# A change to a kernel

A Trainium2 kernel in Tile. Each change is traced through the code before it is run; then its result is given, and at the end why.

## The inputs

From the reference program:

~~~python
D_MODEL = 1024
BATCH = 1
SEQ = 1024
DEPTH = 1
N_ATT_HEADS = 4
ATT_DK = 64
ATT_DV = 2 * ATT_DK
ATT_QK_W = N_ATT_HEADS * 2 * ATT_DK
ATT_V_W = N_ATT_HEADS * ATT_DV
Q_BLOCK = 128
CHUNK = 128
SGU_GROUPS = 4
SGU_GROUP_DIM = 128
SGU_W = SGU_GROUPS * SGU_GROUP_DIM
IN_W = 2 * ATT_QK_W + ATT_V_W + 2 * SGU_W
BRANCH_W = ATT_V_W + SGU_W
N_EXPERTS = 16
CAP_FACTOR = 2
D_FF_EXPERT = 2048
EPS = 1e-6
kernel_name = "hybrid_diffattn_sgu_ec_moe_encoder"
_drawn_inputs = setup_inputs
def setup_inputs(seed: int = 0) -> dict:
    key = jax.random.key(seed)
    ks = jax.random.split(key, 24)
    f32 = jnp.float32
    L, D = DEPTH, D_MODEL
    nrm = lambda k, shape, scale: jax.random.normal(k, shape, f32) * scale
    return {
        "x": jax.random.normal(ks[0], (BATCH, SEQ, D), f32),
        "norm_mix_g": 1.0 + nrm(ks[1], (L, D), 0.02),
        "w_in": nrm(ks[2], (L, D, IN_W), D ** -0.5),
        "w_gate": nrm(ks[3], (L, D, 2 * D), D ** -0.5),
        "b_gate": nrm(ks[4], (L, 2 * D), 0.02),
        "lam_q1": nrm(ks[5], (L, ATT_DK), 0.1),
        "lam_k1": nrm(ks[6], (L, ATT_DK), 0.1),
        "lam_q2": nrm(ks[7], (L, ATT_DK), 0.1),
        "lam_k2": nrm(ks[8], (L, ATT_DK), 0.1),
        "subln_g": 1.0 + nrm(ks[9], (L, ATT_DV), 0.02),
        "sgu_ln_g": 1.0 + nrm(ks[10], (L, SGU_W), 0.02),
        "sgu_ln_b": nrm(ks[11], (L, SGU_W), 0.02),
        "sgu_w": nrm(ks[12], (L, SGU_GROUPS, CHUNK, CHUNK), CHUNK ** -0.5),
        "sgu_b": 1.0 + nrm(ks[13], (L, SGU_GROUPS, CHUNK), 0.02),
        "w_branch": nrm(ks[14], (L, BRANCH_W, D), (BRANCH_W // 2) ** -0.5),
        "w_out": nrm(ks[15], (L, D, D), D ** -0.5),
        "norm_ffn_g": 1.0 + nrm(ks[16], (L, D), 0.02),
        "w_router": nrm(ks[17], (L, D, N_EXPERTS), D ** -0.5),
        "w_e_gate": nrm(ks[18], (L, N_EXPERTS, D, D_FF_EXPERT), D ** -0.5),
        "w_e_up": nrm(ks[19], (L, N_EXPERTS, D, D_FF_EXPERT), D ** -0.5),
        "w_e_down": nrm(ks[20], (L, N_EXPERTS, D_FF_EXPERT, D), D_FF_EXPERT ** -0.5),
        "final_norm_g": 1.0 + nrm(ks[21], (D,), 0.02),
    }
def setup_inputs(seed=0):
    import zlib
    import numpy as np
    out = dict(_drawn_inputs(seed))
    spreads = {}
    factors = {'b_gate': 8.0,
     'lam_q1': 8.0,
     'lam_k2': 3.091,
     'subln_g': 5.011,
     'sgu_ln_g': 6.726,
     'sgu_ln_b': 7.367,
     'sgu_b': 7.644,
     'norm_ffn_g': 4.49,
     'final_norm_g': 2.749}
    for name, (base, spread) in spreads.items():
        noise = np.random.default_rng([zlib.crc32(name.encode()), seed]).standard_normal(out[name].shape)
        drawn = base * np.exp(spread * noise) if base else spread * noise
        out[name] = __import__('jax').numpy.asarray(drawn.astype(out[name].dtype))
    for name, factor in factors.items():
        out[name] = (out[name] * factor).astype(out[name].dtype)
    return out
~~~

## The kernel

This version passes the check below.

~~~python
import math
from contextlib import ExitStack
import concourse.bass as bass
import concourse.tile as tile
from concourse import mybir
from concourse._compat import with_exitstack
F32 = mybir.dt.float32
F32R = mybir.dt.float32r
BF = mybir.dt.bfloat16
I32 = mybir.dt.int32
AF = mybir.ActivationFunctionType
OP = mybir.AluOpType
AX = mybir.AxisListType
S, D = 1024, 1024
H = 4
E, CAP = 16, 128
EPS = 1e-6
LAMBDA_INIT = 0.2
NSLOT = 30
NEXTRA = 16
POOLC = 512
PU, PS_, PG, PV, PQK, PBS, PBA, PO = 0, 4, 8, 24, 28, 36, 40, 44
NPRE = 52
def slope(h):
    return 2.0 ** (-8.0 * (h + 1) / H)
def f32(ap):
    return ap.bitcast(F32)
@with_exitstack
def block_kernel(ctx, tc, x, wpre, wexp, cols, rows, sguw, out):
    nc = tc.nc
    ctx.enter_context(tc.manual_schedule())
    cst = ctx.enter_context(tc.tile_pool(name="cst", bufs=1))
    big = ctx.enter_context(tc.tile_pool(name="big", bufs=1))
    sml = ctx.enter_context(tc.tile_pool(name="sml", bufs=2))
    ext = ExitStack()
    extra = {"pool": ext.enter_context(tc.tile_pool(name="ext0", bufs=1))}
    psp = ctx.enter_context(tc.tile_pool(name="psp", bufs=1, space=bass.MemoryType.PSUM))
    drm = ctx.enter_context(tc.tile_pool(name="drm", bufs=1, space=bass.MemoryType.DRAM))
    def slot(shape, dt, name):
        return big.tile(shape, dt, name=name, tag="s", bufs=NSLOT)
    def slot2(shape, dt, name):
        return extra["pool"].tile(shape, dt, name=name, tag="s2", bufs=NEXTRA)
    def pbig(name, shape=(128, 1024)):
        return psp.tile(list(shape), F32, name=name, tag="P", bufs=3)
    def psml(name, shape=(128, 512)):
        return psp.tile(list(shape), F32, name=name, tag="t", bufs=2)
    mm = nc.tensor.matmul
    raw, hi, lo = {}, {}, {}
    state = {"load": 0, "split": 0, "live2": 0}
    where = {0: False, 1: False}
    NPIECE = NPRE + E * 48
    order, place = [], {}
    for j in range(E * 4 + 1):
        if j < E * 4:
            place["gu", j] = NPRE + len(order)
            order += [j * 12 + k for k in range(8)]
        if j > 0:
            place["down", j - 1] = NPRE + len(order)
            order += [(j - 1) * 12 + 8 + k for k in range(4)]
    def load(i):
        in2 = i >= NPRE and state["live2"] < NEXTRA
        state["live2"] += in2
        where[i] = in2
        t = (slot2 if in2 else slot)([128, 1024], F32, "raw")
        src = wpre[i] if i < NPRE else wexp[order[i - NPRE]]
        nc.sync.dma_start(t, src)
        raw[i] = t
    def split(i):
        h = slot([128, 1024], F32R, "whi")
        l = slot([128, 1024], F32R, "wlo")
        r = raw.pop(i)
        nc.scalar.activation(h, r, AF.Copy)
        nc.vector.tensor_sub(l, r, f32(h))
        hi[i], lo[i] = h, l
        state["live2"] -= where.pop(i)
    def advance(i, sa, ra, end=NPIECE):
        while state["load"] <= min(i + ra, end - 1):
            load(state["load"])
            state["load"] += 1
        while state["split"] <= min(i + sa, end - 1):
            split(state["split"])
            state["split"] += 1
    def stream(i, sa, room):
        while state["split"] <= min(i + sa, NPIECE - 1):
            if state["load"] == state["split"]:
                load(state["load"])
                state["load"] += 1
            split(state["split"])
            state["split"] += 1
        while state["load"] < NPIECE and state["load"] - state["split"] + 2 * (state["split"] - i) < room:
            load(state["load"])
            state["load"] += 1
    def take(i):
        return hi.pop(i), lo.pop(i)
    colt = cst.tile([128, 33 + 128], F32, name="colt")
    nc.gpsimd.dma_start(colt, cols)
    g_mix, b_gate, g_sub, g_ffn = colt[:, 0:8], colt[:, 8:24], colt[:, 24:25], colt[:, 25:33]
    w_r = colt[:, 33:161].rearrange("p (k e) -> p k e", k=8)
    ramp = cst.tile([128, 128], F32, name="ramp")
    nc.gpsimd.iota(ramp, pattern=[[1, 128]], base=0, channel_multiplier=-1,
                   allow_small_or_imprecise_dtypes=True)
    ident = cst.tile([128, 128], F32, name="ident")
    nc.vector.tensor_scalar(ident, ramp, 0.0, None, op0=OP.is_equal)
    tri = cst.tile([128, 128], BF, name="tri")
    nc.vector.tensor_scalar(tri, ramp, 0.0, None, op0=OP.is_ge)
    ones_b = cst.tile([128, 128], BF, name="ones_b")
    nc.vector.memset(ones_b, 1.0)
    ones_f = cst.tile([128, 128], F32, name="ones_f")
    nc.vector.memset(ones_f, 1.0)
    slots_f = cst.tile([128, 128], F32, name="slots_f")
    nc.gpsimd.iota(slots_f, pattern=[[1, 128]], base=1, channel_multiplier=0,
                   allow_small_or_imprecise_dtypes=True)
    tabs = cst.tile([128, 1920], F32, name="tabs")
    nc.gpsimd.iota(tabs, pattern=[[1, 1920]], base=-896, channel_multiplier=-1,
                   allow_small_or_imprecise_dtypes=True)
    stat = cst.tile([128, 8, 8], F32, name="stat")
    acc_d = drm.tile([S, D], F32, name="acc_d")
    h2_d = drm.tile([S, D], F32, name="h2_d")
    gate_d = drm.tile([16, 128, 1024], F32, name="gate_d")
    stk_d = drm.tile([15, 128, 1024], F32R, name="stk_d")
    def bcast_row(t, lo_, n):
        nc.gpsimd.dma_start(t, bass.AP(tensor=rows.tensor, offset=rows.offset + lo_, ap=[[0, 128], [1, n]]))
    def rstd_of(dst, ssq, n, eng=None):
        nc.vector.tensor_scalar(dst, ssq, 1.0 / n, EPS, op0=OP.mult, op1=OP.add)
        nc.vector.reciprocal(dst, dst)
        nc.scalar.activation(dst, dst, AF.Sqrt)
    xt = []
    for t in range(8):
        v = slot([128, 1024], F32, "x")
        nc.sync.dma_start(v, x[t * 128:(t + 1) * 128, :])
        xt.append(v)
        if t == 3:
            load(0)
            load(1)
            state["load"] = 2
    hT = [(slot2([128, 1024], F32R, "hTh"), slot2([128, 1024], F32R, "hTl")) for _ in range(8)]
    def norm_x(n):
        for t in range(4 * n, 4 * n + 4):
            j = slot([128, 1024], F32, "junk")
            nc.scalar.activation(j, xt[t], AF.Square, accum_out=stat[:, 0, t:t + 1])
            rstd_of(stat[:, 1, t:t + 1], stat[:, 0, t:t + 1], D)
            nc.vector.tensor_scalar(xt[t], xt[t], stat[:, 1, t:t + 1], None, op0=OP.mult)
    def turn_x(n):
        for k in range(8):
            p = psml("pT") if k % 2 else pbig("pTb", (128, 512))
            for j in range(4):
                nc.tensor.transpose(p[:, j * 128:(j + 1) * 128], xt[4 * n + j][:, k * 128:(k + 1) * 128], ident)
            h_, l_ = hT[k][0][:, n * 512:(n + 1) * 512], hT[k][1][:, n * 512:(n + 1) * 512]
            nc.scalar.activation(h_, p, AF.Copy, scale=g_mix[:, k:k + 1])
            nc.vector.scalar_tensor_tensor(l_, p, g_mix[:, k:k + 1], f32(h_), op0=OP.mult, op1=OP.subtract)
    def gemm_t(p, w, rh, halves=(0, 1), cut=lambda w, k: w[:, k * 128:(k + 1) * 128], nk=8):
        wh, wl = w
        for ns in (halves if isinstance(halves[0], tuple) else (halves,)):
            for k in range(nk):
                rhh, rhl = rh[k]
                for a, b, first, last in ((wh, rhh, k == 0, False), (wh, rhl, False, False),
                                          (wl, rhh, False, k == nk - 1)):
                    for n in ns:
                        mm(p[:, n * 512:(n + 1) * 512], cut(a, k), b[:, n * 512:(n + 1) * 512],
                           start=first, stop=last)
    def gemm_n(p, lhs, ws):
        for k in range(8):
            lh, ll = lhs(k)
            wh, wl = ws[k // 2]
            wh, wl = wh[:, (k % 2) * 512:(k % 2 + 1) * 512], wl[:, (k % 2) * 512:(k % 2 + 1) * 512]
            mm(p, lh, wh, start=(k == 0), stop=False)
            mm(p, lh, wl, start=False, stop=False)
            mm(p, ll, wh, start=False, stop=(k == 7))
    SA, RA = 2, 5
    norm_x(0)
    turn_x(0)
    advance(PU, 1, 1)
    w0, w1 = take(PU), take(PU + 1)
    pu0, pu1 = pbig("pu"), pbig("pu")
    gemm_t(pu0, w0, hT, halves=(0,))
    norm_x(1)
    gemm_t(pu1, w1, hT, halves=(0,))
    turn_x(1)
    lng = slot([128, 2, 512], F32, "lng")
    bcast_row(lng, 0, 1024)
    sgub = slot([128, 768], F32, "sgub")
    bcast_row(sgub, 1024, 768)
    swt = slot([128, 4, 128], F32, "swt")
    nc.gpsimd.dma_start(swt, sguw)
    uT = []
    for b in range(4):
        if b < 2:
            p = (pu0, pu1)[b]
            gemm_t(p, (w0, w1)[b], hT, halves=(1,))
        else:
            advance(PU + b, SA, RA)
            p = pbig("pu")
            gemm_t(p, take(PU + b), hT)
        u = slot([128, 1024], F32, "uT")
        nc.scalar.activation(u, p, AF.Gelu)
        uT.append(u)
    xt = w0 = w1 = None
    def col_tok(t):
        return lambda k: (hT[k][0][:, t * 128:(t + 1) * 128], hT[k][1][:, t * 128:(t + 1) * 128])
    advance(PS_, 3, 5)
    ws = [take(PS_ + j) for j in range(4)]
    sn = []
    for tp in range(4):
        p = pbig("psn")
        v = slot([128, 2, 512], F32, "sn")
        for j in range(2):
            t = 2 * tp + j
            gemm_n(p[:, j * 512:(j + 1) * 512], col_tok(t), ws)
            nc.scalar.activation(v[:, j], p[:, j * 512:(j + 1) * 512], AF.Gelu, accum_out=stat[:, 2, t:t + 1])
            nc.vector.tensor_scalar(stat[:, 3, t:t + 1], stat[:, 2, t:t + 1], -1.0 / 512, None, op0=OP.mult)
            nc.vector.tensor_scalar(v[:, j], v[:, j], stat[:, 3, t:t + 1], None, op0=OP.add)
            jk = slot([128, 512], F32, "junk")
            nc.scalar.activation(jk, v[:, j], AF.Square, accum_out=stat[:, 4, t:t + 1])
        sn.append(v)
    ws = None
    rstd_of(stat[:, 5, :], stat[:, 4, :], 512)
    for t in range(8):
        v = sn[t // 2][:, t % 2]
        nc.vector.scalar_tensor_tensor(v, v, stat[:, 5, t:t + 1], lng[:, 0], op0=OP.mult, op1=OP.mult)
        nc.vector.tensor_add(v, v, lng[:, 1])
    nc.scalar.activation(tabs, tabs, AF.Abs)
    nc.scalar.activation(tabs, tabs, AF.Copy, scale=-1.0)
    lam = cst.tile([128, 4], F32, name="lam")
    lj = cst.tile([128, 64], F32, name="lj")
    for j in range(2):
        o = 512 + 128 * j
        nc.vector.scalar_tensor_tensor(lj, sgub[:, o:o + 64], 1.0, sgub[:, o + 64:o + 128], op0=OP.mult,
                                       op1=OP.mult, accum_out=lam[:, j:j + 1])
    def gate_block(b):
        advance(PG + b, SA, RA)
        p = pbig("pg")
        gemm_t(p, take(PG + b), hT)
        g = slot([128, 1024], F32, "gst")
        nc.scalar.activation(g, p, AF.Sigmoid, bias=b_gate[:, b:b + 1])
        nc.gpsimd.dma_start(gate_d[b], g)
    for b in range(2):
        gate_block(b)
    bT = uT
    for g in range(4):
        p = pbig("pz")
        for c in range(8):
            mm(p[:, c * 128:(c + 1) * 128], sn[c // 2][:, c % 2, g * 128:(g + 1) * 128], swt[:, g, :],
               start=True, stop=True)
        z = slot([128, 8, 128], F32, "z")
        nc.vector.tensor_tensor(z, p.rearrange("p (c t) -> p c t", c=8),
                                sgub[:, None, g * 128:(g + 1) * 128].to_broadcast([128, 8, 128]), op=OP.add)
        nc.vector.tensor_mul(uT[g], uT[g], z.rearrange("p c t -> p (c t)"))
    for b in range(2, 16):
        gate_block(b)
    nc.scalar.activation(lam[:, 0:2], lam[:, 0:2], AF.Exp)
    nc.vector.tensor_sub(lam[:, 2:3], lam[:, 1:2], lam[:, 0:1])
    nc.vector.tensor_scalar(lam[:, 2:3], lam[:, 2:3], -LAMBDA_INIT, None, op0=OP.add)
    advance(PV, 3, 5)
    ws = [take(PV + j) for j in range(4)]
    vv = [(slot([128, 8, 128], F32R, "vh"), slot([128, 8, 128], F32R, "vl")) for _ in range(H)]
    for tp in range(4):
        p = pbig("pv")
        for j in range(2):
            gemm_n(p[:, j * 512:(j + 1) * 512], col_tok(2 * tp + j), ws)
        pr = p.rearrange("p (a h d) -> p a h d", a=2, h=H)
        for h, (vh, vl) in enumerate(vv):
            nc.scalar.activation(vh[:, 2 * tp:2 * tp + 2], pr[:, :, h], AF.Copy)
            nc.vector.tensor_sub(vl[:, 2 * tp:2 * tp + 2], pr[:, :, h], f32(vh[:, 2 * tp:2 * tp + 2]))
    ws = None
    stk = {}
    for h in range(H):
        Q = [slot([128, 1024], F32R, f"Q{c}") for c in range(2)]
        K = [slot([128, 1024], F32R, f"K{c}") for c in range(2)]
        LQ = slot([128, 1024], F32R, "LQ")
        LK = slot([128, 1024], F32R, "LK")
        for j, (dst, lw, sc) in enumerate(((Q, LQ, 0.125 / slope(h)), (K, LK, 1.0))):
            advance(PQK + 2 * h + j, 1, 3, PBS)
            p = pbig("pqk")
            gemm_t(p, take(PQK + 2 * h + j), hT)
            for c in range(2):
                r, o = slice(64 * c, 64 * c + 64), slice(64 - 64 * c, 128 - 64 * c)
                nc.scalar.activation(dst[c][r], p[r], AF.Copy, scale=sc)
                nc.vector.scalar_tensor_tensor(lw[r], p[r], sc, f32(dst[c][r]), op0=OP.mult, op1=OP.subtract)
                nc.gpsimd.dma_start(dst[c][o], dst[c][r] if j == 0 else lw[r])
        st = [Q[0], Q[1], K[0], K[1], LQ]
        if h >= 1:
            for j in range(5):
                nc.gpsimd.dma_start(stk_d[(h - 1) * 5 + j], st[j])
        else:
            stk[h] = st
    hT = None
    ext.close()
    att = ExitStack()
    attp = att.enter_context(tc.tile_pool(name="attp", bufs=1))
    oT = []
    steps = [(h, qt) for h in range(H) for qt in range(8)]
    PR, AA, AT, ZZ = {}, {}, {}, {}
    ssq = cst.tile([128, 32], F32, name="ssq")
    zall = cst.tile([128, 2, 32], F32, name="zall")
    def scores(i):
        h, qt = steps[i]
        Q0, Q1, K0, K1, LQ = stk[h]
        PR[i] = []
        for c, (Qc, Kc) in enumerate(((Q0, K0), (Q1, K1))):
            p = pbig("pS")
            r = slice(64 * c, 64 * c + 64)
            qs = slice(qt * 128, qt * 128 + 128)
            for n in range(2):
                ns = slice(n * 512, n * 512 + 512)
                mm(p[:, ns], Qc[:, qs], Kc[:, ns], start=True, stop=False)
                mm(p[:, ns], LQ[r, qs], Kc[r, ns], start=False, stop=True)
            PR[i].append(p)
        if qt == 7:
            stk.pop(h)
    def biasmax(i, c):
        h, qt = steps[i]
        if c == 0:
            ZZ[i] = sml.tile([128, 8], F32, name="zz", bufs=4)
        s = slot([128, 1024], F32, "sc")
        nc.vector.tensor_tensor_reduce(s, PR[i][c], tabs[:, 896 - qt * 128:1920 - qt * 128], -slope(h), 3.0e38,
                                       op0=OP.add, op1=OP.min, accum_out=ZZ[i][:, c:c + 1])
        PR[i][c] = s
    def expo(i, c):
        s = PR[i][c]
        nc.scalar.activation(s, s, AF.Exp, bias=ZZ[i][:, c:c + 1], scale=-1.0, accum_out=zall[:, c, i:i + 1])
    def weight(i):
        zz = ZZ.pop(i)
        p0, p1 = PR.pop(i)
        nc.vector.reciprocal(zz[:, 2:3], zall[:, 1, i:i + 1])
        nc.vector.scalar_tensor_tensor(zz[:, 3:4], zz[:, 2:3], zall[:, 0, i:i + 1], lam[:, 2:3], op0=OP.mult,
                                       op1=OP.mult)
        a, b = slice(0, POOLC), slice(POOLC, 1024)
        nc.gpsimd.tensor_tensor(p1[:, a], p1[:, a], zz[:, 3:4].to_broadcast([128, POOLC]), op=OP.mult)
        nc.gpsimd.tensor_tensor(p0[:, a], p0[:, a], p1[:, a], op=OP.add)
        nc.vector.scalar_tensor_tensor(p0[:, b], p1[:, b], zz[:, 3:4], p0[:, b], op0=OP.mult, op1=OP.add)
        AA[i] = p0
    def turn(i):
        a = AA[i]
        p = pbig("pA", (128, 8, 128))
        for k in range(8):
            nc.tensor.transpose(p[:, k, :], a[:, k * 128:(k + 1) * 128], ident)
        AA[i] = p
    def a_hi(i):
        qt = steps[i][1]
        if qt % 4 == 0:
            AT[0] = attp.tile([128, 8, 512], F32R, name="aTh", bufs=2)
            AT[1] = attp.tile([128, 8, 512], F32R, name="aTl", bufs=2)
        q4 = (qt % 4) * 128
        nc.scalar.activation(AT[0][:, :, q4:q4 + 128], AA[i], AF.Copy)
    def a_lo(i):
        h, qt = steps[i]
        q4 = (qt % 4) * 128
        nc.vector.tensor_sub(AT[1][:, :, q4:q4 + 128], AA.pop(i), f32(AT[0][:, :, q4:q4 + 128]))
        if qt % 4 == 3:
            for part in range(4):
                todo.append((h, qt // 4, AT[0], AT[1], part))
    todo = []
    OA = {}
    def av():
        if not todo:
            return
        h, g, th, tl, part = todo.pop(0)
        if part == 0:
            if g == 0:
                oT.append(slot([128, 1024], F32, "oT"))
            OA[0] = psml("pO")
        p = OA[0]
        vh, vl = vv[h]
        for k in range(2 * part, 2 * part + 2):
            mm(p, vh[:, k, :], th[:, k, :], start=(k == 0), stop=False)
            mm(p, vl[:, k, :], th[:, k, :], start=False, stop=False)
            mm(p, vh[:, k, :], tl[:, k, :], start=False, stop=(k == 7))
        if part == 3:
            nc.scalar.activation(oT[h][:, g * 512:g * 512 + 512], p, AF.Copy)
    n = len(steps)
    for i in range(-1, n + 6):
        if i + 1 < n:
            h, qt = steps[i + 1]
            if h < 3 and qt < 5:
                stk.setdefault(h + 1, []).append(slot([128, 1024], F32R, f"ST{qt}"))
                nc.gpsimd.dma_start(stk[h + 1][qt], stk_d[h * 5 + qt])
            if (h, qt) == (3, 4):
                advance(PBS - 1, 0, 3)
            scores(i + 1)
        if 0 < i <= n:
            turn(i - 1)
            a_hi(i - 1)
        av()
        if i + 1 < n:
            biasmax(i + 1, 0)
            expo(i + 1, 0)
        if 0 <= i < n:
            weight(i)
        if i + 1 < n:
            biasmax(i + 1, 1)
            expo(i + 1, 1)
        if 0 < i <= n:
            a_lo(i - 1)
    vv = None
    att.close()
    moe = ExitStack()
    extra["pool"] = moe.enter_context(tc.tile_pool(name="ext1", bufs=1))
    bhl = []
    for g in range(4):
        bh, bl = slot([128, 1024], F32R, "bh"), slot([128, 1024], F32R, "bl")
        nc.scalar.activation(bh, bT[g], AF.Copy)
        nc.vector.tensor_sub(bl, bT[g], f32(bh))
        bhl.append((bh, bl))
    bT = uT = None
    g_sub8 = cst.tile([128, 1], F32, name="g_sub8")
    nc.vector.tensor_scalar(g_sub8, g_sub, 1.0 - LAMBDA_INIT, None, op0=OP.mult)
    ahl = []
    def sumsq():
        p2 = psml("pq", (128, 32))
        for h in range(H):
            sq = slot([128, 1024], F32, "sq")
            nc.scalar.activation(sq, oT[h], AF.Square)
            for j in range(8):
                mm(p2[:, h * 8 + j:h * 8 + j + 1], sq[:, j * 128:(j + 1) * 128], ones_f[:, 0:1], start=True,
                   stop=True)
        zinv = cst.tile([128, 32], F32, name="zinv")
        nc.vector.reciprocal(zinv, zall[:, 0])
        nc.vector.tensor_tensor(ssq, p2, zinv, op=OP.mult)
        nc.vector.tensor_mul(ssq, ssq, zinv)
        rstd_of(ssq, ssq, 128)
        nc.vector.tensor_mul(ssq, ssq, zinv)
    def subln(h):
        ah, al = slot([128, 1024], F32R, "ah"), slot([128, 1024], F32R, "al")
        sq = slot([128, 1024], F32, "sq")
        p = pbig("pss")
        for j in range(8):
            nc.tensor.transpose(p[:, j * 128:(j + 1) * 128], ssq[:, h * 8 + j:h * 8 + j + 1].to_broadcast([128, 128]),
                                ident)
        nc.vector.scalar_tensor_tensor(sq, oT[h], g_sub8, p, op0=OP.mult, op1=OP.mult)
        nc.scalar.activation(ah, sq, AF.Copy)
        nc.vector.tensor_sub(al, sq, f32(ah))
        ahl.append((ah, al))
    def gate_in(b):
        g = slot([128, 1024], F32, "gin")
        nc.sync.dma_start(g, gate_d[b])
        return g
    mx = []
    for dt in range(8):
        if dt % 2 == 0:
            advance(PBS + dt // 2, SA, RA)
            w = take(PBS + dt // 2)
        m = gate_in(8 + dt)
        p = pbig("pys")
        gemm_t(p, w, bhl, nk=4, cut=lambda w, k, o=(dt % 2) * 512: w[:, o + k * 128:o + (k + 1) * 128])
        nc.vector.tensor_mul(m, m, p)
        mx.append(m)
        if dt == 1:
            sumsq()
        if 3 <= dt < 7:
            subln(dt - 3)
    oT = bhl = None
    mT = [(slot2([128, 8, 128], F32R, "mh"), slot2([128, 8, 128], F32R, "ml")) for _ in range(8)]
    state["live2"] = 16
    for dt in range(8):
        if dt % 2 == 0:
            advance(PBA + dt // 2, SA, RA)
            w = take(PBA + dt // 2)
        ga = gate_in(dt)
        p = pbig("pya")
        gemm_t(p, w, ahl, nk=4, cut=lambda w, k, o=(dt % 2) * 512: w[:, o + k * 128:o + (k + 1) * 128])
        nc.vector.tensor_mul(ga, ga, p)
        nc.vector.tensor_add(ga, ga, mx[dt])
        mx[dt] = None
        for t, (mh, ml) in enumerate(mT):
            nc.scalar.activation(mh[:, dt, :], ga[:, t * 128:(t + 1) * 128], AF.Copy)
            nc.vector.tensor_sub(ml[:, dt, :], ga[:, t * 128:(t + 1) * 128], f32(mh[:, dt, :]))
    ahl = None
    gfb = slot([128, 1024], F32, "gfb")
    bcast_row(gfb, 1792, 1024)
    wr = cst.tile([128, 8, 16], F32, name="wr")
    nc.vector.tensor_tensor(wr, w_r, g_ffn[:, :, None].to_broadcast([128, 8, 16]), op=OP.mult)
    advance(PO, 7, 7)
    wo = [take(PO + k) for k in range(8)]
    def prefetch(n):
        for _ in range(n):
            load(state["load"])
            state["load"] += 1
    aff = cst.tile([128, 8, 16], F32, name="aff")
    theta = cst.tile([16, 1], F32, name="theta")
    def sort_steps(t):
        pt = psml("paT", (16, 128))
        nc.tensor.transpose(pt, aff[:, t, :], ident)
        cur = sml.tile([16, 128], F32, name="row", bufs=2)
        nc.vector.tensor_scalar(cur, pt, 1.0 if t == 0 else -1.0, None, op0=OP.mult)
        dst = sml.tile([16, 128], F32, name="srt", bufs=4)
        for r in range(16):
            yield
            nc.vector.max(dst[:, 8 * r:8 * r + 8], cur)
            if r < 15:
                yield
                nx = sml.tile([16, 128], F32, name="srw", bufs=4)
                nc.vector.match_replace(nx, dst[:, 8 * r:8 * r + 8], cur, -3.0e38)
                cur = nx
        SRT[t] = dst
    def merge_steps(t):
        m = sml.tile([16, 128], F32, name="bit", bufs=4)
        yield
        nc.vector.scalar_tensor_tensor(m, SRT.pop(t), -1.0, SRT.pop("top"), op0=OP.mult, op1=OP.max)
        d = 64 if t < 7 else 0
        while d:
            nx = sml.tile([16, 128], F32, name="bit", bufs=4)
            a = m.rearrange("p (b two d) -> p b two d", two=2, d=d)
            b = nx.rearrange("p (b two d) -> p b two d", two=2, d=d)
            yield
            nc.vector.tensor_tensor(b[:, :, 0], a[:, :, 0], a[:, :, 1], op=OP.max)
            yield
            nc.vector.tensor_tensor(b[:, :, 1], a[:, :, 0], a[:, :, 1], op=OP.min)
            m = nx
            d //= 2
        SRT["top"] = m
    SRT = {}
    def weave(*gens):
        gens = list(gens)
        while gens:
            for g in list(gens):
                if next(g, gens) is gens:
                    gens.remove(g)
    def some(g, n):
        for _ in range(n):
            next(g, None)
    X2, RS = {}, {}
    def out_mm(t, hooks):
        xr = slot([128, 1024], F32, "xr")
        nc.sync.dma_start(xr, x[t * 128:(t + 1) * 128, :])
        p = pbig("po")
        mh, ml = mT[t]
        for k in range(8):
            if k in hooks:
                hooks[k]()
            wh, wl = wo[k]
            for a, b, f, l in ((mh, wh, k == 0, False), (mh, wl, False, False), (ml, wh, False, k == 7)):
                for n in range(2):
                    mm(p[:, n * 512:(n + 1) * 512], a[:, k, :], b[:, n * 512:(n + 1) * 512], start=f, stop=l)
        state["live2"] -= 2
        prefetch(2)
        X2[t] = xr, p
    def add_x(t):
        xr, p = X2[t]
        nc.vector.tensor_add(xr, xr, p)
        nc.gpsimd.dma_start(acc_d[t * 128:t * 128 + 128, :], xr)
        X2[t] = xr
    RT = {}
    def route_a(t):
        xr = X2[t]
        xT = slot([128, 8, 128], F32, "xT")
        pt = pbig("pxT", (128, 8, 128))
        for k in range(8):
            nc.tensor.transpose(pt[:, k, :], xr[:, k * 128:(k + 1) * 128], ident)
        h2 = slot([128, 1024], F32, "h2")
        rs = sml.tile([128, 8], F32, name="rs", bufs=3)
        nc.scalar.activation(h2, xr, AF.Square, accum_out=rs[:, 0:1])
        nc.scalar.activation(xT, pt, AF.Copy)
        rstd_of(rs[:, 1:2], rs[:, 0:1], D)
        nc.gpsimd.tensor_tensor(h2, xr, rs[:, 1:2].to_broadcast([128, 1024]), op=OP.mult)
        nc.gpsimd.tensor_tensor(h2, h2, gfb, op=OP.mult)
        nc.gpsimd.dma_start(h2_d[t * 128:t * 128 + 128, :], h2)
        RT[t] = xT, rs
    def route_b(t):
        xT, rs = RT.pop(t)
        pl = psml("pl", (128, 16))
        for k in range(8):
            mm(pl, xT[:, k, :], wr[:, k, :], start=(k == 0), stop=(k == 7))
        nc.vector.tensor_reduce(rs[:, 2:3], pl, axis=AX.X, op=OP.max)
        nc.vector.scalar_tensor_tensor(rs[:, 3:4], rs[:, 2:3], -1.0, rs[:, 1:2], op0=OP.mult, op1=OP.mult)
        nc.scalar.activation(aff[:, t, :], pl, AF.Exp, bias=rs[:, 3:4], scale=rs[:, 1:2], accum_out=rs[:, 4:5])
        nc.vector.reciprocal(rs[:, 5:6], rs[:, 4:5])
        nc.vector.tensor_scalar(aff[:, t, :], aff[:, t, :], rs[:, 5:6], None, op0=OP.mult)
    sorts = {}
    def start_sort(t):
        sorts[t] = sort_steps(t)
        some(sorts[t], 1)
        if t == 1:
            SRT["top"] = SRT.pop(0)
    for t in range(8):
        hooks = {}
        if t >= 2:
            hooks[1] = lambda: start_sort(t - 2)
        if t >= 1:
            hooks[4] = lambda: route_a(t - 1)
        out_mm(t, hooks)
        if t >= 2:
            weave(*([sorts.pop(t - 2)] + ([merge_steps(t - 3)] if t >= 4 else [])))
        if t >= 1:
            route_b(t - 1)
        add_x(t)
    start_sort(6)
    route_a(7)
    s6, m5 = sorts.pop(6), merge_steps(5)
    for _ in range(8):
        some(s6, 1)
        some(m5, 1)
    route_b(7)
    some(s6, 2)
    some(m5, 2)
    start_sort(7)
    weave(s6, m5, sorts.pop(7))
    weave(merge_steps(6))
    weave(merge_steps(7))
    nc.vector.tensor_reduce(theta, SRT["top"], axis=AX.X, op=OP.min)
    mT = wo = None
    prefetch(18)
    pth = psml("pth", (128, 16))
    nc.tensor.transpose(pth, theta.to_broadcast([16, 128]), ident[:16, :16])
    thb = cst.tile([128, 16], F32, name="thb")
    nc.vector.tensor_copy(thb, pth)
    thbb = thb[:, None, :].to_broadcast([128, 8, 16])
    gt = cst.tile([128, 8, 16], BF, name="gt")
    eq = cst.tile([128, 8, 16], BF, name="eq")
    nc.vector.tensor_tensor(eq, aff, thbb, op=OP.is_equal)
    nc.vector.tensor_tensor(gt, aff, thbb, op=OP.is_gt)
    def prefix(p, m, last):
        mm(p, tri, m, start=True, stop=False)
        for t in range(1, 8):
            mm(p[:, t:, :], ones_b, m[:, t - 1:t, :].to_broadcast([128, 8 - t, 16]), start=False,
               stop=last and t == 7)
    pc = psml("pc", (128, 8, 16))
    prefix(pc, eq, False)
    for t in range(8):
        mm(pc, ones_b, gt[:, t:t + 1, :].to_broadcast([128, 8, 16]), start=False, stop=(t == 7))
    sel = cst.tile([128, 8, 16], BF, name="sel")
    nc.vector.scalar_tensor_tensor(sel, pc, float(CAP), eq, op0=OP.is_le, op1=OP.mult)
    nc.vector.tensor_add(sel, sel, gt)
    pc2 = psml("pc2", (128, 8, 16))
    prefix(pc2, sel, True)
    slotm = cst.tile([128, 8, 16], F32, name="slotm")
    nc.vector.tensor_tensor(slotm, pc2, sel, op=OP.mult)
    aux = cst.tile([128, 8, 16, 5], BF, name="aux")
    tmp = cst.tile([128, 8, 16], F32, name="auxt")
    nc.gpsimd.iota(aux[:, :, :, 0], pattern=[[1, 8], [0, 16]], base=0, channel_multiplier=0,
                   allow_small_or_imprecise_dtypes=True)
    nc.gpsimd.iota(aux[:, :, :, 1], pattern=[[0, 8], [0, 16]], base=0, channel_multiplier=1,
                   allow_small_or_imprecise_dtypes=True)
    nc.vector.tensor_copy(aux[:, :, :, 2], aff)
    nc.vector.tensor_tensor(tmp, aff, aux[:, :, :, 2], op=OP.subtract)
    nc.vector.tensor_copy(aux[:, :, :, 3], tmp)
    nc.vector.tensor_tensor(aux[:, :, :, 4], tmp, aux[:, :, :, 3], op=OP.subtract)
    IDX, GV, XS, XT, HT, GU = {}, {}, {}, {}, {}, {}
    def prep(e):
        oh = slot([128, 8, 128], BF, "oh")
        nc.vector.tensor_tensor(oh, slots_f[:, None, :].to_broadcast([128, 8, 128]),
                                slotm[:, :, e:e + 1].to_broadcast([128, 8, 128]), op=OP.is_equal)
        pa = psml("pa", (128, 8))
        for t in range(8):
            mm(pa[:, 0:5], oh[:, t, :], aux[:, t, e, :], start=(t == 0), stop=(t == 7))
        ax = sml.tile([128, 8], F32, name="ax", bufs=3)
        nc.vector.tensor_copy(ax[:, 0:5], pa[:, 0:5])
        idx = sml.tile([128, 1], I32, name="idx", bufs=3)
        nc.vector.scalar_tensor_tensor(idx, ax[:, 0:1], 128.0, ax[:, 1:2], op0=OP.mult, op1=OP.add)
        nc.vector.tensor_add(ax[:, 5:6], ax[:, 2:3], ax[:, 3:4])
        nc.vector.tensor_add(ax[:, 6:7], ax[:, 5:6], ax[:, 4:5])
        xs = slot([128, 1024], F32, "xs")
        nc.gpsimd.indirect_dma_start(out=xs, out_offset=None, in_=h2_d[:, :],
                                     in_offset=bass.IndirectOffsetOnAxis(ap=idx[:, :1], axis=0))
        IDX[e], GV[e], XS[e] = idx, ax[:, 6:7], xs
    def xst(e):
        xh, xl = slot([128, 8, 128], F32R, "xh"), slot([128, 8, 128], F32R, "xl")
        for j in range(2):
            pt = psml("pxs", (128, 4, 128))
            for k in range(4):
                nc.tensor.transpose(pt[:, k, :], XS[e][:, (4 * j + k) * 128:(4 * j + k + 1) * 128], ident)
            js = slice(4 * j, 4 * j + 4)
            nc.scalar.activation(xh[:, js], pt, AF.Copy)
            nc.vector.tensor_sub(xl[:, js], pt, f32(xh[:, js]))
        XS.pop(e)
        XT[e] = (xh, xl)
    MSA, ROOM = 4, 33
    def gu(e, q, mid):
        xh, xl = XT[e]
        p = pbig("pgu")
        base = place["gu", e * 4 + q]
        for k in range(8):
            if k == 4:
                mid()
            stream(base + k, MSA, ROOM)
            wh, wl = take(base + k)
            for a, b, f, l in ((xh, wh, k == 0, False), (xh, wl, False, False), (xl, wh, False, k == 7)):
                for n in range(2):
                    mm(p[:, n * 512:(n + 1) * 512], a[:, k, :], b[:, n * 512:(n + 1) * 512], start=f, stop=l)
        hh = slot([128, 2, 512], F32, "hh")
        nc.scalar.activation(hh[:, 0], p[:, 0:512], AF.Silu)
        nc.vector.tensor_mul(hh[:, 1], hh[:, 0], p[:, 512:1024])
        HT[e, q] = hh
    Y = {}
    def turn_h(e, q):
        hh = HT[e, q]
        pt = psml("pht", (128, 4, 128))
        for f in range(4):
            nc.tensor.transpose(pt[:, f, :], hh[:, 1, f * 128:(f + 1) * 128], ident)
        ht = slot([128, 2, 4, 128], F32R, "ht")
        nc.scalar.activation(ht[:, 0], pt, AF.Copy)
        nc.vector.tensor_sub(ht[:, 1], pt, f32(ht[:, 0]))
        HT[e, q] = ht
    def down(e, q):
        ht = HT.pop((e, q))
        if q == 0:
            Y[e] = pbig("py")
        p = Y[e]
        base = place["down", e * 4 + q]
        for f in range(4):
            stream(base + f, MSA, ROOM)
            wh, wl = take(base + f)
            st, en = q == 0 and f == 0, q == 3 and f == 3
            for a, b, s_, l in ((0, wh, st, False), (0, wl, False, False), (1, wh, False, en)):
                for n in range(2):
                    mm(p[:, n * 512:(n + 1) * 512], ht[:, a, f, :], b[:, n * 512:(n + 1) * 512],
                       start=s_, stop=l)
        if q == 3 and e == E - 1:
            y = slot([128, 1024], F32, "y")
            j = slot([128, 1024], F32, "fj")
            nc.vector.scalar_tensor_tensor(y, p, GV[e], LAST[0], op0=OP.mult, op1=OP.add)
            rs = sml.tile([128, 8], F32, name="rs", bufs=3)
            nc.scalar.activation(j, y, AF.Square, accum_out=rs[:, 0:1])
            rstd_of(rs[:, 1:2], rs[:, 0:1], D)
            nc.vector.scalar_tensor_tensor(j, y, rs[:, 1:2], LAST[1], op0=OP.mult, op1=OP.mult)
            nc.gpsimd.indirect_dma_start(out=out[:, :], out_offset=bass.IndirectOffsetOnAxis(
                ap=IDX[e][:, :1], axis=0), in_=j, in_offset=None)
        elif q == 3:
            y = slot([128, 1024], F32, "y")
            nc.scalar.activation(y, p, AF.Copy, scale=GV[e])
            nc.gpsimd.indirect_dma_start(out=acc_d[:, :], out_offset=bass.IndirectOffsetOnAxis(
                ap=IDX[e][:, :1], axis=0), in_=y, in_offset=None, compute_op=OP.add)
            Y.pop(e)
    LAST = []
    def finals_in():
        gn = slot([128, 1024], F32, "gn")
        bcast_row(gn, 2816, 1024)
        own = slot([128, 1024], F32, "own")
        nc.gpsimd.indirect_dma_start(out=own, out_offset=None, in_=acc_d[:, :],
                                     in_offset=bass.IndirectOffsetOnAxis(ap=IDX[E - 1][:, :1], axis=0))
        LAST.extend((own, gn))
        for t in range(8):
            v = slot([128, 1024], F32, "fx")
            nc.sync.dma_start(v, acc_d[t * 128:(t + 1) * 128, :])
            LAST.append(v)
    def finals_out():
        rs = cst.tile([128, 2, 8], F32, name="rsf")
        fx, gn = LAST[2:], LAST[1]
        for t in range(8):
            j = slot([128, 1024], F32, "fj")
            nc.scalar.activation(j, fx[t], AF.Square, accum_out=rs[:, 0, t:t + 1])
        rstd_of(rs[:, 1], rs[:, 0], D)
        for t in range(8):
            nc.vector.scalar_tensor_tensor(fx[t], fx[t], rs[:, 1, t:t + 1], gn, op0=OP.mult, op1=OP.mult)
            nc.sync.dma_start(out[t * 128:(t + 1) * 128, :], fx[t])
    prep(0)
    stream(NPRE, 3, 37)
    xst(0)
    prev = None
    for e in range(E):
        for q in range(4):
            def mid():
                if prev:
                    turn_h(*prev)
                if q == 2 and e + 1 < E:
                    xst(e + 1)
                if q == 0 and e + 1 < E:
                    prep(e + 1)
            gu(e, q, mid)
            if (e, q) == (E - 1, 3):
                finals_in()
            if prev:
                down(*prev)
            prev = (e, q)
    turn_h(*prev)
    stream(NPIECE - 4, 4, ROOM)
    finals_out()
    down(*prev)
    moe.close()
def _pack(inputs):
    import numpy as np
    a = {k: np.asarray(v) for k, v in inputs.items()}
    w_in, w_gate, w_br, w_out = a["w_in"][0], a["w_gate"][0], a["w_branch"][0], a["w_out"][0]
    def cols(w):
        return [b.reshape(8, 128, 128).transpose(1, 0, 2).reshape(128, 1024)
                for b in np.split(w, w.shape[1] // 128, axis=1)]
    def wide(w):
        return [w[256 * j:256 * j + 256].reshape(2, 128, 512).transpose(1, 0, 2).reshape(128, 1024)
                for j in range(4)]
    def branch(w):
        v = w.reshape(4, 128, 4, 2, 128).transpose(2, 1, 3, 0, 4)
        return [v[j].reshape(128, 1024) for j in range(4)]
    q, k, v, u, s = (w_in[:, 512 * j:512 * j + 512] for j in range(5))
    qk = [m for pair in zip(cols(q), cols(k)) for m in pair]
    pre = cols(u) + wide(s) + cols(w_gate) + wide(v) + qk + branch(w_br[512:]) + branch(w_br[:512]) \
        + [w_out[128 * j:128 * j + 128] for j in range(8)]
    wpre = np.stack(pre)
    ex = np.empty((E, 4, 12, 128, 1024), w_out.dtype)
    gate, up, down = a["w_e_gate"][0], a["w_e_up"][0], a["w_e_down"][0]
    ex[:, :, :8, :, :512] = gate.reshape(E, 8, 128, 4, 512).transpose(0, 3, 1, 2, 4)
    ex[:, :, :8, :, 512:] = up.reshape(E, 8, 128, 4, 512).transpose(0, 3, 1, 2, 4)
    ex[:, :, 8:] = down.reshape(E, 4, 4, 128, 1024)
    colv = np.concatenate([a["norm_mix_g"][0].reshape(8, 128).T, a["b_gate"][0].reshape(16, 128).T,
                           a["subln_g"][0].reshape(1, 128).T, a["norm_ffn_g"][0].reshape(8, 128).T,
                           a["w_router"][0].reshape(8, 128, 16).transpose(1, 0, 2).reshape(128, 128)], axis=1)
    rowv = np.concatenate([a["sgu_ln_g"][0], a["sgu_ln_b"][0], a["sgu_b"][0].reshape(-1),
                           a["lam_q1"][0], a["lam_k1"][0], a["lam_q2"][0], a["lam_k2"][0],
                           a["norm_ffn_g"][0], a["final_norm_g"]])
    sguw = a["sgu_w"][0].transpose(2, 0, 1)
    return [("x", a["x"][0]), ("wpre", wpre), ("wexp", ex.reshape(E * 48, 128, 1024)), ("cols", colv),
            ("rows", rowv), ("sguw", sguw)]
def kernel(**inputs):
    import numpy as _np
    import concourse.bacc as _bacc
    from concourse.bass_utils import run_bass_kernel_spmd as _run
    nc = _bacc.Bacc("TRN2", target_bir_lowering=False, num_devices=1)
    arrays, args = {}, []
    for name, a in _pack(inputs):
        a = _np.ascontiguousarray(a)
        arrays[name] = a
        args.append(nc.dram_tensor(name, a.shape, mybir.dt.from_np(a.dtype), kind="ExternalInput").ap())
    args.append(nc.dram_tensor("out_0", (S, D), F32, kind="ExternalOutput").ap())
    with tile.TileContext(nc) as tc:
        block_kernel(tc, *args)
    r = _run(nc, [arrays], core_ids=[0])
    return r.results[0]["out_0"].reshape(1, S, D)
~~~

## The check

Each version is built for the chip and then run in the instruction-level simulator with its race detector on. The run must end, and the outputs must be finite and agree with the reference within bounds. A version can fail by a data race, a semaphore race, a deadlock, NaN or inf, wrong values, a read of memory that it has not written, or a refusal by the build. The simulator fills memory that was never written with NaN and refuses most reads of bytes that still belong to an earlier tile. Tile gives a tile its slot at its first write; tiles of one tag take their slots in the order in which the code first writes them, while other ready work may be reordered; a deadlock over slots is found when the kernel is built.

## Change 1, to the kernel above

~~~diff
--- before.py
+++ after.py
@@ -19,6 +19,7 @@
 NSLOT = 30
 NEXTRA = 16
 POOLC = 512
+FILL = (0, 2, 2, 1)
 PU, PS_, PG, PV, PQK, PBS, PBA, PO = 0, 4, 8, 24, 28, 36, 40, 44
 NPRE = 52
 def slope(h):
@@ -337,134 +338,194 @@
         AA[i] = p
     def a_hi(i):
         qt = steps[i][1]
-        if qt % 4 == 0:
-            AT[0] = attp.tile([128, 8, 512], F32R, name="aTh", bufs=2)
-            AT[1] = attp.tile([128, 8, 512], F32R, name="aTl", bufs=2)
-        q4 = (qt % 4) * 128
-        nc.scalar.activation(AT[0][:, :, q4:q4 + 128], AA[i], AF.Copy)
+        if qt % 2 == 0:
+            AT[0] = attp.tile([128, 8, 256], F32R, name="aTh", bufs=2)
+            AT[1] = attp.tile([128, 8, 256], F32R, name="aTl", bufs=2)
+        q2 = (qt % 2) * 128
+        nc.scalar.activation(AT[0][:, :, q2:q2 + 128], AA[i], AF.Copy)
     def a_lo(i):
         h, qt = steps[i]
-        q4 = (qt % 4) * 128
-        nc.vector.tensor_sub(AT[1][:, :, q4:q4 + 128], AA.pop(i), f32(AT[0][:, :, q4:q4 + 128]))
-        if qt % 4 == 3:
-            for part in range(4):
-                todo.append((h, qt // 4, AT[0], AT[1], part))
+        q2 = (qt % 2) * 128
+        nc.vector.tensor_sub(AT[1][:, :, q2:q2 + 128], AA.pop(i), f32(AT[0][:, :, q2:q2 + 128]))
+        if qt % 2 == 1:
+            for part in range(2):
+                todo.append((h, qt // 2, AT[0], AT[1], part))
     todo = []
     OA = {}
     def av():
         if not todo:
             return
         h, g, th, tl, part = todo.pop(0)
-        if part == 0:
+        if part == 0 and g % 2 == 0:
             if g == 0:
                 oT.append(slot([128, 1024], F32, "oT"))
             OA[0] = psml("pO")
-        p = OA[0]
+        p = OA[0][:, (g % 2) * 256:(g % 2 + 1) * 256]
         vh, vl = vv[h]
-        for k in range(2 * part, 2 * part + 2):
+        for k in range(4 * part, 4 * part + 4):
             mm(p, vh[:, k, :], th[:, k, :], start=(k == 0), stop=False)
             mm(p, vl[:, k, :], th[:, k, :], start=False, stop=False)
             mm(p, vh[:, k, :], tl[:, k, :], start=False, stop=(k == 7))
-        if part == 3:
-            nc.scalar.activation(oT[h][:, g * 512:g * 512 + 512], p, AF.Copy)
+        if part == 1:
+            nc.scalar.activation(oT[h][:, g * 256:g * 256 + 256], p, AF.Copy)
+            if g == 3:
+                vv[h] = None
+    bhl = []
+    def split_b(g):
+        bh = attp.tile([128, 1024], F32R, name="bh", bufs=4)
+        bl = attp.tile([128, 1024], F32R, name="bl", bufs=4)
+        nc.scalar.activation(bh, bT[g], AF.Copy)
+        nc.vector.tensor_sub(bl, bT[g], f32(bh))
+        bT[g] = None
+        bhl.append((bh, bl))
+    def gate_in(b):
+        g = slot([128, 1024], F32, "gin")
+        nc.sync.dma_start(g, gate_d[b])
+        return g
+    late = []
+    def finish(m, ns, p, dt):
+        nc.vector.tensor_mul(m[:, ns], m[:, ns], p)
+        if ns.stop == 1024:
+            nc.sync.dma_start(gate_d[8 + dt], m)
+    def branch_b():
+        for dt in range(8):
+            if dt % 2 == 0:
+                w = take(PBS + dt // 2)
+            m = gate_in(8 + dt)
+            for n in range(2):
+                if dt % 2 and n == 0:
+                    advance(PBS + dt // 2 + 1, 0, 1)
+                ns = slice(n * 512, n * 512 + 512)
+                p = psml("pys")
+                for k in range(4):
+                    o = (dt % 2) * 512 + k * 128
+                    for c, (x_, y_) in enumerate(((0, 0), (0, 1), (1, 0))):
+                        mm(p, w[x_][:, o:o + 128], bhl[k][y_][:, ns], start=(k == 0 and c == 0),
+                           stop=(k == 3 and c == 2))
+                    if k == 1:
+                        yield
+                late.append((finish, m, ns, p, dt))
+                yield
+    g_sub8 = cst.tile([128, 1], F32, name="g_sub8")
+    nc.vector.tensor_scalar(g_sub8, g_sub, 1.0 - LAMBDA_INIT, None, op0=OP.mult)
+    zinv = cst.tile([128, 32], F32, name="zinv")
+    ahl = []
+    def squares(h):
+        sq = slot([128, 1024], F32, "sq")
+        nc.scalar.activation(sq, oT[h], AF.Square)
+        return sq
+    def sumsq(hs, sqs):
+        p = pbig("pq", (128, 32))
+        for h, sq in zip(hs, sqs):
+            for j in range(8):
+                mm(p[:, h * 8 + j:h * 8 + j + 1], sq[:, j * 128:(j + 1) * 128], ones_f[:, 0:1], start=True,
+                   stop=True)
+        c = slice(8 * hs[0], 8 * hs[-1] + 8)
+        nc.vector.reciprocal(zinv[:, c], zall[:, 0, c])
+        nc.vector.tensor_tensor(ssq[:, c], p[:, c], zinv[:, c], op=OP.mult)
+        nc.vector.tensor_mul(ssq[:, c], ssq[:, c], zinv[:, c])
+        rstd_of(ssq[:, c], ssq[:, c], 128)
+        nc.vector.tensor_mul(ssq[:, c], ssq[:, c], zinv[:, c])
+    def subln(h):
+        ah, al = slot([128, 1024], F32R, "ah"), slot([128, 1024], F32R, "al")
+        sq = slot([128, 1024], F32, "sq")
+        p = pbig("pss")
+        for j in range(8):
+            c = h * 8 + j
+            nc.tensor.transpose(p[:, j * 128:(j + 1) * 128], ssq[:, c:c + 1].to_broadcast([128, 128]), ident)
+        nc.vector.scalar_tensor_tensor(sq, oT[h], g_sub8, p, op0=OP.mult, op1=OP.mult)
+        nc.scalar.activation(ah, sq, AF.Copy)
+        nc.vector.tensor_sub(al, sq, f32(ah))
+        oT[h] = None
+        ahl.append((ah, al))
     n = len(steps)
-    for i in range(-1, n + 6):
+    fill = branch_b()
+    SQ = {}
+    for i in range(-1, n + 3):
         if i + 1 < n:
             h, qt = steps[i + 1]
             if h < 3 and qt < 5:
                 stk.setdefault(h + 1, []).append(slot([128, 1024], F32R, f"ST{qt}"))
                 nc.gpsimd.dma_start(stk[h + 1][qt], stk_d[h * 5 + qt])
-            if (h, qt) == (3, 4):
-                advance(PBS - 1, 0, 3)
             scores(i + 1)
         if 0 < i <= n:
             turn(i - 1)
             a_hi(i - 1)
         av()
+        if i == -1:
+            advance(PBS, 0, 1)
+        if i >= 1:
+            for _ in range(FILL[i] if i < len(FILL) else 1):
+                next(fill, None)
         if i + 1 < n:
             biasmax(i + 1, 0)
             expo(i + 1, 0)
         if 0 <= i < n:
             weight(i)
+        if -1 <= i < 1:
+            split_b(2 * i + 2)
         if i + 1 < n:
             biasmax(i + 1, 1)
             expo(i + 1, 1)
+        if -1 <= i < 1:
+            split_b(2 * i + 3)
         if 0 < i <= n:
             a_lo(i - 1)
+        while late:
+            f, *args = late.pop(0)
+            f(*args)
+        if 28 <= i < 31:
+            SQ[i - 28] = squares(i - 28)
+        if i == 31:
+            sumsq(range(3), [SQ.pop(h) for h in range(3)])
+        if 32 <= i < 35:
+            subln(i - 32)
     vv = None
+    sq = squares(3)
+    for _ in range(4):
+        next(fill, None)
+    sumsq((3,), (sq,))
+    for _ in fill:
+        pass
+    while late:
+        f, *args = late.pop(0)
+        f(*args)
+    bT = uT = bhl = None
     att.close()
     moe = ExitStack()
     extra["pool"] = moe.enter_context(tc.tile_pool(name="ext1", bufs=1))
-    bhl = []
-    for g in range(4):
-        bh, bl = slot([128, 1024], F32R, "bh"), slot([128, 1024], F32R, "bl")
-        nc.scalar.activation(bh, bT[g], AF.Copy)
-        nc.vector.tensor_sub(bl, bT[g], f32(bh))
-        bhl.append((bh, bl))
-    bT = uT = None
-    g_sub8 = cst.tile([128, 1], F32, name="g_sub8")
-    nc.vector.tensor_scalar(g_sub8, g_sub, 1.0 - LAMBDA_INIT, None, op0=OP.mult)
-    ahl = []
-    def sumsq():
-        p2 = psml("pq", (128, 32))
-        for h in range(H):
-            sq = slot([128, 1024], F32, "sq")
-            nc.scalar.activation(sq, oT[h], AF.Square)
-            for j in range(8):
-                mm(p2[:, h * 8 + j:h * 8 + j + 1], sq[:, j * 128:(j + 1) * 128], ones_f[:, 0:1], start=True,
-                   stop=True)
-        zinv = cst.tile([128, 32], F32, name="zinv")
-        nc.vector.reciprocal(zinv, zall[:, 0])
-        nc.vector.tensor_tensor(ssq, p2, zinv, op=OP.mult)
-        nc.vector.tensor_mul(ssq, ssq, zinv)
-        rstd_of(ssq, ssq, 128)
-        nc.vector.tensor_mul(ssq, ssq, zinv)
-    def subln(h):
-        ah, al = slot([128, 1024], F32R, "ah"), slot([128, 1024], F32R, "al")
-        sq = slot([128, 1024], F32, "sq")
-        p = pbig("pss")
-        for j in range(8):
-            nc.tensor.transpose(p[:, j * 128:(j + 1) * 128], ssq[:, h * 8 + j:h * 8 + j + 1].to_broadcast([128, 128]),
-                                ident)
-        nc.vector.scalar_tensor_tensor(sq, oT[h], g_sub8, p, op0=OP.mult, op1=OP.mult)
-        nc.scalar.activation(ah, sq, AF.Copy)
-        nc.vector.tensor_sub(al, sq, f32(ah))
-        ahl.append((ah, al))
-    def gate_in(b):
-        g = slot([128, 1024], F32, "gin")
-        nc.sync.dma_start(g, gate_d[b])
-        return g
-    mx = []
+    mT = [(slot2([128, 8, 128], F32R, "mh"), slot2([128, 8, 128], F32R, "ml")) for _ in range(8)]
+    state["live2"] = 16
+    def branch_a(p, w, dt, ks):
+        for k in ks:
+            o = (dt % 2) * 512 + k * 128
+            for c, (x_, y_) in enumerate(((0, 0), (0, 1), (1, 0))):
+                for n in range(2):
+                    ns = slice(n * 512, n * 512 + 512)
+                    mm(p[:, ns], w[x_][:, o:o + 128], ahl[k][y_][:, ns], start=(k == 0 and c == 0),
+                       stop=(k == 3 and c == 2))
+    P = {}
     for dt in range(8):
         if dt % 2 == 0:
-            advance(PBS + dt // 2, SA, RA)
-            w = take(PBS + dt // 2)
-        m = gate_in(8 + dt)
-        p = pbig("pys")
-        gemm_t(p, w, bhl, nk=4, cut=lambda w, k, o=(dt % 2) * 512: w[:, o + k * 128:o + (k + 1) * 128])
-        nc.vector.tensor_mul(m, m, p)
-        mx.append(m)
-        if dt == 1:
-            sumsq()
-        if 3 <= dt < 7:
-            subln(dt - 3)
-    oT = bhl = None
-    mT = [(slot2([128, 8, 128], F32R, "mh"), slot2([128, 8, 128], F32R, "ml")) for _ in range(8)]
-    state["live2"] = 16
-    for dt in range(8):
-        if dt % 2 == 0:
-            advance(PBA + dt // 2, SA, RA)
+            advance(PBA + dt // 2, 1, 3)
             w = take(PBA + dt // 2)
-        ga = gate_in(dt)
-        p = pbig("pya")
-        gemm_t(p, w, ahl, nk=4, cut=lambda w, k, o=(dt % 2) * 512: w[:, o + k * 128:o + (k + 1) * 128])
-        nc.vector.tensor_mul(ga, ga, p)
-        nc.vector.tensor_add(ga, ga, mx[dt])
-        mx[dt] = None
+        ga, gb = gate_in(dt), gate_in(8 + dt)
+        if dt == 0:
+            P[0], P[1] = pbig("pya"), pbig("pya")
+            branch_a(P[0], w, 0, range(3))
+            branch_a(P[1], w, 1, range(3))
+            subln(3)
+        if dt > 1:
+            P[dt] = pbig("pya")
+            branch_a(P[dt], w, dt, range(4))
+        else:
+            branch_a(P[dt], w, dt, (3,))
+        nc.vector.tensor_mul(ga, ga, P.pop(dt))
+        nc.vector.tensor_add(ga, ga, gb)
         for t, (mh, ml) in enumerate(mT):
             nc.scalar.activation(mh[:, dt, :], ga[:, t * 128:(t + 1) * 128], AF.Copy)
             nc.vector.tensor_sub(ml[:, dt, :], ga[:, t * 128:(t + 1) * 128], f32(mh[:, dt, :]))
-    ahl = None
+    ahl = oT = None
     gfb = slot([128, 1024], F32, "gfb")
     bcast_row(gfb, 1792, 1024)
     wr = cst.tile([128, 8, 16], F32, name="wr")
~~~

### Trace

1. Hunks in order.
- `FILL = (0, 2, 2, 1)`: `next(fill)` calls per trip.
- `a_hi`/`a_lo`: `aTh`/`aTl` shrink to [128,8,256]; two `todo` parts per two query tiles.
- `av`: one "t" tile `pO` holds two groups, halves `(g % 2) * 256`; copy at `part == 1`.
- `split_b`: `bh`, `bl` move to `attp`, bufs 4.
- `branch_b`/`finish`/`late`: the SGU branch runs inside the loop on "t" tiles `pys`, result stored to `gate_d[8 + dt]`.
- `squares`, `sumsq` (`pq` now tag "P"), `subln` move into the loop.
- Loop ends at `n + 3`; a tail drains `fill`.
- `branch_a`: reloads `gb`, interleaves `P[0]`, `P[1]`, `subln(3)`.

2. `av` timing. `a_lo(i - 1)` queues parts when step i-1 is odd, so at even i. Step s is consumed at i = s+2 and s+3. Step 31: i = 33, 34, and the loop ends at 34. `oT[2]` completes at i = 26, before `squares(2)` at 30; `oT[3]` at 34, before `squares(3)`. `aTh` for steps (0,1) is last read at i = 4, and the third tile is first written at i = 5. Two buffers suffice.

3. Does group g = 1 spoil g = 0 in the shared bank? g = 0 ends with `stop=(k == 7)` at i = 4 and is copied then; g = 1 starts at i = 5. The Trainium skill, "PSUM — Partial Sum Buffer", states that `first_mm` clears bits and not data, so g = 0 survives, and its group is already closed. `pys` is another live tile in the other bank. Tile orders the copy against the later matmuls of that bank.

4. Generator count. 16 units, two `next` calls each. Calls: i=1: 1,2; i=2: 3,4; i=3: 5; after that trip i runs call i+2. Unit u starts at call 2u+1, so at i = 2u-1 for u ≥ 2, issues its last matmuls at i = 2u, and `finish` is written at the end of trip 2u. Call 32 falls at i = 30; call 33 exhausts the generator, so the tail drains nothing. `bhl` is filled at i = -1 and 0, ahead of call 1.

5. Tag "t", two slots: can a write wait on a release behind it? `pO` tiles start at i = 3, 7, 11, ... and are last read at 6, 10, ..., so one is always live. i=1: unit 0 takes slot A, finished at the end of 1. i=2: unit 1 takes B, finished at the end of 2. i=3: `pO` then unit 2 take both freed slots. Unit 2 is finished at 4; unit 3 starts at 5, finished at 6. At 7 both are free again. Last: unit 15 over 29–30, `pO` 31–34. Each release needs only instructions written earlier.

6. Tag "P", three slots. Trip i holds two `pS` and one `pA`. `pA` of trip i is released by `a_lo`, which needs `a_hi`. At i = 30 `scores(31)` is the last; `pq` at the end of 31 and `pss` at 32–34 come with at most `pA` beside them. In `branch_a`: `P[0]`, `P[1]`, `pss` make three, and `pss` is released before `P[2]`.

7. Weights. Before the loop load = split = 36 (`end=PBS`). `advance(PBS, 0, 1)` loads 36, 37, splits 36. At dt = 1, `advance(37, 0, 1)` loads 38, splits 37, taken at dt = 2. At dt = 7, `advance(40, 0, 1)` loads 41, splits 40. `advance(PBA, 1, 3)` then loads 42, 43 and splits 41. Every `take` follows its split. All indices are below `NPRE`, so none uses the closed `ext0` pool.

8. Statistics. `zall[:, 0, 0:24]` is complete once `expo(23, 0)` runs at i = 22; `sumsq(range(3))` reads only columns 0–23 of `p`, each written by a one-column matmul. Head 3 uses 24–31 after the loop. `zinv` and `ssq` are written under slice `c` before being read. `tensor_tensor` takes one PSUM input. `ahl` fills in head order, entry 3 before `branch_a(P[0], w, 0, (3,))`. Its two halves are separate banks, each opened at k = 0.

9. `gate_d[8 + dt]`: loaded into `m`, both halves multiplied, stored when `ns.stop == 1024`, reloaded as `gb`. It is a tile of pool `drm`, so Tile adds the waits. The sum `ga*p + gb` equals the old `mx` path.

10. SBUF of `attp`. Before: 2 tags × 2 × 16 KiB = 64 KiB. After: 2 × 2 × 8 + 2 × 4 × 4 = 64 KiB. No growth.

11. Tag "s", 30 slots. At loop start: `uT` 4, `vv` 8, `stk[0]` 5, since `LK` is dead: 17.
- i = -1: ST0 18, raws 20, split 22 then 21, two `sc` 23, `uT` 0,1 freed 21.
- i = 0: ST1 22, `sc` 24, one freed by `weight(0)`, `uT` freed: 21.
- `sc` peaks at four: `p0`, `p1` of step i plus two new, with `p0` of i-1 freed by `turn`.
- i = 3: `vv` 8, stk 10, `oT` 1, w 2, raw 1, `m` 1, `sc` 4 = 27.
- i = 3 runs call 5 (dt = 1, n = 0): raw 38 and a split pair add 3 while `w` 36 stays in use until unit 3 ends at i = 6.

12. Correcting the i = 3 total: `vv` 8, stk 10, `oT` 1, `w` 36 2, `w` 37 2, raw 38 1, `m` 1 = 25, raw 37 freed by the split. With `sc` 4: 29. At the split instant: raw 37 is live, `sc` is 2: 28. `m` of dt = 0 may await its store, which depends on nothing later. Trips 4–5 hold at 29; `scores(7)` at i = 6 frees 5.

13. Later heads. `stk[1]` is in use, `stk[2]` loads over i = 7..11. `vv[0]` is last read at i = 10. At i = 10: `vv` 8, stk 9, `oT` 1, dt = 2 ended at i = 10 (units 4, 5 over 7–10): w 2, raw 1, `m` 1, `sc` 4 = 26. At i = 11: `vv` 6, stk 10, `oT` 2, dt = 3: w 4, raw 1, `m` 1, `sc` 4 = 28. Head 2 at i = 19: `vv` 4, stk 10, `oT` 3, weights 5, `m` 1, `sc` 4 = 27. At i = 30: `vv` 2, stk freed, `oT` 4, `w` 39 2, `w` 40 2, raw 1, `m` 1, `sq` 3, `sc` 4: far below.

14. After the loop: `ahl` 8, `w` 40 and 41 4, raws 2, `ga`/`gb` 2, `sq`, `oT[3]`: under 20. `advance(PO, 7, 7)` needs 16 plus raws, with `ahl` dead.

15. Order among tags: `ST` tiles are written by their DMA right at creation; `oT` is created at part 0 and first written at part 1. Later "s" tiles are written before it, which step 12 overcounts by one on trip 3. Slots follow the writes, so this creates no cycle.

16. Weighing. No step reaches a failure. Tag "s" is tight, at 29 of 30 on trips 4–5. The riskiest new access is the second group in the `pO` bank, closed by `if part == 1:` copying g = 0 after its `stop`, before g = 1 starts. The forecast is a pass.

Verdict before the run: it passes the check (chance of passing: 80 in 100).

### Result

The version passed the check.

## Why change 1 passed

A near version deadlocked:

~~~text
DeadlockException: Deadlock detected!
Tile pq_4281 (needed by I-4282, InstMatmult from kernel.py::421) is waiting for a slot of tag 't' of pool 'psp' (bufs=2); all of that tag's slots are held by pO_4129, pys_4259.
If the tiles on a line above must be live at the same time, raise bufs= for their tag or give some of them another tag.
  line 878, in kernel: with tile.TileContext(nc) as tc:
~~~

From that version to this one (the hunks that bear on the fault; 3 others are left out):

~~~diff
--- before.py
+++ after.py
@@ -416,13 +415,14 @@
         nc.scalar.activation(sq, oT[h], AF.Square)
         return sq
-    def sumsq(h, sq):
-        p = psml("pq", (128, 8))
-        for j in range(8):
-            mm(p[:, j:j + 1], sq[:, j * 128:(j + 1) * 128], ones_f[:, 0:1], start=True, stop=True)
-        c = slice(8 * h, 8 * h + 8)
+    def sumsq(hs, sqs):
+        p = pbig("pq", (128, 32))
+        for h, sq in zip(hs, sqs):
+            for j in range(8):
+                mm(p[:, h * 8 + j:h * 8 + j + 1], sq[:, j * 128:(j + 1) * 128], ones_f[:, 0:1], start=True,
+                   stop=True)
+        c = slice(8 * hs[0], 8 * hs[-1] + 8)
         nc.vector.reciprocal(zinv[:, c], zall[:, 0, c])
-        nc.vector.tensor_tensor(ssq[:, c], p, zinv[:, c], op=OP.mult)
+        nc.vector.tensor_tensor(ssq[:, c], p[:, c], zinv[:, c], op=OP.mult)
         nc.vector.tensor_mul(ssq[:, c], ssq[:, c], zinv[:, c])
-    def fac(c):
         rstd_of(ssq[:, c], ssq[:, c], 128)
         nc.vector.tensor_mul(ssq[:, c], ssq[:, c], zinv[:, c])
@@ -479,8 +477,6 @@
         if 28 <= i < 31:
             SQ[i - 28] = squares(i - 28)
-        if 29 <= i < 32:
-            sumsq(i - 29, SQ.pop(i - 29))
         if i == 31:
-            fac(slice(0, 24))
+            sumsq(range(3), [SQ.pop(h) for h in range(3)])
         if 32 <= i < 35:
             subln(i - 32)
~~~

The tightest place is PSUM tag "t" (`psml`, `bufs=2`). Once `branch_b` runs inside the attention loop, `pO` holds one slot over trips 3–6, 7–10, ..., 27–30, 31–34. Each `pys` from unit 2 on holds the other over trips 2u-1 and 2u. At the end of every odd trip from 3 to 29 both slots are taken.

The near version put `p = psml("pq", (128, 8))` under `if 29 <= i < 32:`. At the end of trip 29, `pO` of head 3 (trips 27–30) and `pys` of unit 15 (trips 29–30) are open, likely the message's `pO_4129` and `pys_4259`. Their last matmuls come in trip 30, after `I-4282` in the code. The kernel's `ctx.enter_context(tc.manual_schedule())` makes TensorE issue its instructions in the order written, so `pq_4281` waits for a release queued behind it. The message gives the rule: tiles live together cannot exceed `bufs`. The build found this, so no program reached a chip.

This version has `p = pbig("pq", (128, 32))` at `if i == 31:`, on tag "P" with three slots. `scores` has ended and each `pA` is released by `a_lo` in its own trip. `subln` uses `pbig("pss")`, as it did before the change.

The trace in hindsight. Steps 5 and 6 decided it: two live tiles on "t", and `pq` and `pss` on "P".

Step 11, "`sc` peaks at four", is one too high in code order: `weight(i)` is the last reader of `p1` and is written before `biasmax(i + 1, 1)`, so three `sc` tiles must be live together. The totals of steps 12, 13 and 16 carry that extra tile. The second weight pair comes with call 5 at i = 3, as step 11 says, so trips 4 and 5 each need `vv` 8, stk 10, `oT` 1, weights 4, raw 1, `m` 1, `sc` 3 = 28, and the 29 of steps 12 and 16 is an upper bound.

Step 13, "`oT` 2" at i = 11 and "`oT` 3" at i = 19, are each one too high: `oT[1]` is first written at i = 12 and `oT[2]` at i = 20, and a tile takes its slot at its first write.

The build settles that tag "s" fits in 30 slots.

To carry over. When a change weaves a second matmul group into a loop on a PSUM tag with `bufs=2`, list per trip which tiles of that tag are open. Under `tc.manual_schedule()`, a further tile first written by a matmul while both holders still have matmuls later in the code cannot get a slot.
